# Prompt attention: query RMS norm and gain folded into rotary tables, transposed keys and the score reduction

A Trainium2 kernel in raw Bass, reviewed for correctness before it was run.

## The reference

~~~python
import jax, jax.numpy as jnp
from jax import lax
import numpy as np
D_MODEL = 1024
BATCH = 1
SEQ = 1024
DEPTH = 1
DEC_BATCH = 8
DEC_SEQ = 8
PAST_LEN = 1024
PAGE_SIZE = 128
C_CONV = D_MODEL // 2
HEAD_DIM = 64
N_HEADS = D_MODEL // (2 * HEAD_DIM)
N_KV_HEADS = N_HEADS // 2
GROUP = N_HEADS // N_KV_HEADS
N_IDX_HEADS = 16
IDX_DIM = 64
TOPK_MAX = 256
Q_BLOCK = 128
CONV_WIDTH = 31
ROPE_THETA = 500000.0
ROPE_FRACTION = 4
D_MIX = C_CONV + N_HEADS * HEAD_DIM
D_FF = -(-(8 * D_MODEL) // (3 * 256)) * 256
IN_SPLIT_SIZES = (C_CONV, C_CONV, N_HEADS * HEAD_DIM, N_KV_HEADS * HEAD_DIM,
                  N_KV_HEADS * HEAD_DIM, N_IDX_HEADS * IDX_DIM, IDX_DIM)
D_IN = sum(IN_SPLIT_SIZES) + N_IDX_HEADS
kernel_name = 'hymba_conformer_dsa_decoder_step'
def rms_norm(x, g, eps=1e-6):
    xf = x.astype(jnp.float32)
    y = xf * lax.rsqrt(jnp.mean(xf * xf, axis=-1, keepdims=True) + eps)
    return (y * g.astype(jnp.float32)).astype(x.dtype)
def layer_norm(x, g, b, eps=1e-5):
    xf = x.astype(jnp.float32)
    mu = jnp.mean(xf, axis=-1, keepdims=True)
    xc = xf - mu
    y = xc * lax.rsqrt(jnp.mean(xc * xc, axis=-1, keepdims=True) + eps)
    return (y * g.astype(jnp.float32) + b.astype(jnp.float32)).astype(x.dtype)
def rope_partial(x, pos):
    rd = x.shape[-1] // ROPE_FRACTION
    half = rd // 2
    inv_freq = ROPE_THETA ** (-jnp.arange(half, dtype=jnp.float32) / half)
    ang = pos.astype(jnp.float32)[:, None] * inv_freq[None, :]
    cos = jnp.cos(ang)[:, None, :]
    sin = jnp.sin(ang)[:, None, :]
    xr = x[..., :rd].astype(jnp.float32)
    x1, x2 = xr[..., :half], xr[..., half:]
    rot = jnp.concatenate([x1 * cos - x2 * sin, x2 * cos + x1 * sin], axis=-1)
    return jnp.concatenate([rot.astype(x.dtype), x[..., rd:]], axis=-1)
def mixer_inputs(x, pos, norm_g, w_in, q_norm_g, k_norm_g):
    B, T, _ = x.shape
    h = rms_norm(x, norm_g)
    z = jnp.einsum('btd,de->bte', h, w_in)
    offs = np.cumsum(IN_SPLIT_SIZES).tolist()
    u_val, u_gate, q, k, v, qi, ki, wi = jnp.split(z, offs, axis=-1)
    u = u_val * jax.nn.sigmoid(u_gate)
    q = rope_partial(rms_norm(q.reshape(B, T, N_HEADS, HEAD_DIM), q_norm_g), pos)
    k = rope_partial(rms_norm(k.reshape(B, T, N_KV_HEADS, HEAD_DIM), k_norm_g), pos)
    v = v.reshape(B, T, N_KV_HEADS, HEAD_DIM)
    qi = rope_partial(qi.reshape(B, T, N_IDX_HEADS, IDX_DIM), pos)
    ki = rope_partial(ki[:, :, None, :], pos)[:, :, 0, :]
    wi = wi * ((N_IDX_HEADS * IDX_DIM) ** -0.5)
    return u, q, k, v, qi, ki, wi
def conv_mixer(u, past_u, dw_w, dw_b, ln_g, ln_b):
    full = jnp.concatenate([past_u, u], axis=1)
    y = lax.conv_general_dilated(full, dw_w[:, None, :], window_strides=(1,), padding='VALID',
                                 dimension_numbers=('NWC', 'WIO', 'NWC'),
                                 feature_group_count=C_CONV) + dw_b
    y = jax.nn.silu(layer_norm(y, ln_g, ln_b))
    return y, full[:, -(CONV_WIDTH - 1):]
def indexer_topk(qi, wi, ki, q_pos, topk):
    s = jnp.einsum('bthd,bsd->bths', qi.astype(jnp.float32), ki.astype(jnp.float32))
    score = jnp.einsum('bths,bth->bts', jax.nn.relu(s), wi.astype(jnp.float32))
    key_pos = jnp.arange(ki.shape[1], dtype=jnp.int32)
    causal = key_pos[None, :] <= q_pos[:, None]
    score = jnp.where(causal[None], score, -jnp.inf)
    _, sel = lax.top_k(score, topk)
    valid = sel <= q_pos[None, :, None]
    return sel, valid
def sparse_attend(q, k_sel, v_sel, valid):
    B, T = q.shape[:2]
    qg = q.reshape(B, T, N_KV_HEADS, GROUP, HEAD_DIM).astype(jnp.float32)
    s = jnp.einsum('btgrd,btkgd->btgrk', qg, k_sel.astype(jnp.float32)) * (HEAD_DIM ** -0.5)
    s = jnp.where(valid[:, :, None, None, :], s, -jnp.inf)
    p = jax.nn.softmax(s, axis=-1)
    o = jnp.einsum('btgrk,btkgd->btgrd', p, v_sel.astype(jnp.float32))
    return o.reshape(B, T, N_HEADS * HEAD_DIM).astype(q.dtype)
def prompt_attention(q, k, v, qi, wi, ki, topk):
    B, S = q.shape[:2]
    nb = S // Q_BLOCK
    bidx = jnp.arange(B)[:, None, None]
    def to_blocks(a):
        return jnp.moveaxis(a.reshape(B, nb, Q_BLOCK, *a.shape[2:]), 1, 0)
    def one_block(args):
        qb, qib, wib, pos_b = args
        sel, valid = indexer_topk(qib, wib, ki, pos_b, topk)
        return sparse_attend(qb, k[bidx, sel], v[bidx, sel], valid)
    pos = jnp.arange(S, dtype=jnp.int32).reshape(nb, Q_BLOCK)
    out = lax.map(one_block, (to_blocks(q), to_blocks(qi), to_blocks(wi), pos))
    return jnp.moveaxis(out, 0, 1).reshape(B, S, N_HEADS * HEAD_DIM)
def sample_attention(layer, q, k_new, v_new, qi, wi, ki_new, q_pos,
                     cache_k, cache_v, cache_idx_k, page_table, topk):
    DB, T = q.shape[:2]
    past = page_table.shape[1] * PAGE_SIZE
    bidx = jnp.arange(DB)[:, None, None]
    ki_past = cache_idx_k[layer, page_table].reshape(DB, past, IDX_DIM)
    ki_all = jnp.concatenate([ki_past, ki_new.astype(ki_past.dtype)], axis=1)
    sel, valid = indexer_topk(qi, wi, ki_all, q_pos, topk)
    in_past = (sel < past)[..., None, None]
    sp = jnp.minimum(sel, past - 1)
    phys = page_table[bidx, sp // PAGE_SIZE]
    off = sp % PAGE_SIZE
    sn = jnp.clip(sel - past, 0, T - 1)
    k_sel = jnp.where(in_past, cache_k[layer, phys, off], k_new[bidx, sn])
    v_sel = jnp.where(in_past, cache_v[layer, phys, off], v_new[bidx, sn])
    return sparse_attend(q, k_sel, v_sel, valid)
def merge_and_ffn(x, conv_out, attn_out, w_out, ffn_norm_g, w_gate, w_up, w_down):
    mix = jnp.concatenate([conv_out, attn_out.astype(conv_out.dtype)], axis=-1)
    x = x + jnp.einsum('bte,ed->btd', mix, w_out)
    h = rms_norm(x, ffn_norm_g)
    f = jax.nn.silu(jnp.einsum('btd,df->btf', h, w_gate)) * jnp.einsum('btd,df->btf', h, w_up)
    return x + jnp.einsum('btf,fd->btd', f, w_down)
def setup_inputs(seed: int = 0) -> dict:
    key = jax.random.key(seed)
    ks = jax.random.split(key, 24)
    f32 = jnp.float32
    n_pages = PAST_LEN // PAGE_SIZE
    n_used = DEC_BATCH * n_pages
    n_pool = n_used + n_used // 4
    def nrm(k, shape, scale=1.0):
        return jax.random.normal(k, shape, f32) * scale
    page_table = jax.random.permutation(ks[0], n_pool)[:n_used].reshape(DEC_BATCH, n_pages).astype(jnp.int32)
    return {
        'x_prompt': nrm(ks[1], (BATCH, SEQ, D_MODEL)),
        'x_sample': nrm(ks[2], (DEC_BATCH, DEC_SEQ, D_MODEL)),
        'cache_k': nrm(ks[3], (DEPTH, n_pool, PAGE_SIZE, N_KV_HEADS, HEAD_DIM)),
        'cache_v': nrm(ks[4], (DEPTH, n_pool, PAGE_SIZE, N_KV_HEADS, HEAD_DIM)),
        'cache_idx_k': nrm(ks[5], (DEPTH, n_pool, PAGE_SIZE, IDX_DIM)),
        'state_conv': nrm(ks[6], (DEPTH, DEC_BATCH, CONV_WIDTH - 1, C_CONV), 0.5),
        'page_table': page_table,
        'attn_norm_g': 1.0 + nrm(ks[7], (DEPTH, D_MODEL), 0.1),
        'w_in': nrm(ks[8], (DEPTH, D_MODEL, D_IN), D_MODEL ** -0.5),
        'q_norm_g': 1.0 + nrm(ks[9], (DEPTH, HEAD_DIM), 0.1),
        'k_norm_g': 1.0 + nrm(ks[10], (DEPTH, HEAD_DIM), 0.1),
        'conv_dw_w': nrm(ks[11], (DEPTH, CONV_WIDTH, C_CONV), CONV_WIDTH ** -0.5),
        'conv_dw_b': nrm(ks[12], (DEPTH, C_CONV), 0.01),
        'conv_ln_g': 1.0 + nrm(ks[13], (DEPTH, C_CONV), 0.1),
        'conv_ln_b': nrm(ks[14], (DEPTH, C_CONV), 0.01),
        'w_out': nrm(ks[15], (DEPTH, D_MIX, D_MODEL), D_MIX ** -0.5),
        'ffn_norm_g': 1.0 + nrm(ks[16], (DEPTH, D_MODEL), 0.1),
        'w_gate': nrm(ks[17], (DEPTH, D_MODEL, D_FF), D_MODEL ** -0.5),
        'w_up': nrm(ks[18], (DEPTH, D_MODEL, D_FF), D_MODEL ** -0.5),
        'w_down': nrm(ks[19], (DEPTH, D_FF, D_MODEL), D_FF ** -0.5),
    }
def reference(x_prompt, x_sample, cache_k, cache_v, cache_idx_k, state_conv, page_table,
              attn_norm_g, w_in, q_norm_g, k_norm_g, conv_dw_w, conv_dw_b, conv_ln_g, conv_ln_b,
              w_out, ffn_norm_g, w_gate, w_up, w_down):
    B, S = x_prompt.shape[:2]
    DB, T = x_sample.shape[:2]
    past = page_table.shape[1] * PAGE_SIZE
    topk_p = min(TOPK_MAX, S // 4)
    topk_s = min(TOPK_MAX, (past + T) // 4)
    pos_p = jnp.arange(S, dtype=jnp.int32)
    pos_s = past + jnp.arange(T, dtype=jnp.int32)
    xp, xs = x_prompt, x_sample
    kp_l, vp_l, ip_l, cp_l, ks_l, vs_l, is_l, cs_l = [], [], [], [], [], [], [], []
    for l in range(DEPTH):
        u, q, k, v, qi, ki, wi = mixer_inputs(xp, pos_p, attn_norm_g[l], w_in[l], q_norm_g[l], k_norm_g[l])
        zero_buf = jnp.zeros((B, CONV_WIDTH - 1, C_CONV), u.dtype)
        conv_out, conv_state = conv_mixer(u, zero_buf, conv_dw_w[l], conv_dw_b[l], conv_ln_g[l], conv_ln_b[l])
        attn_out = prompt_attention(q, k, v, qi, wi, ki, topk_p)
        xp = merge_and_ffn(xp, conv_out, attn_out, w_out[l], ffn_norm_g[l], w_gate[l], w_up[l], w_down[l])
        kp_l.append(k); vp_l.append(v); ip_l.append(ki); cp_l.append(conv_state)
        u, q, k, v, qi, ki, wi = mixer_inputs(xs, pos_s, attn_norm_g[l], w_in[l], q_norm_g[l], k_norm_g[l])
        conv_out, conv_state = conv_mixer(u, state_conv[l].astype(u.dtype), conv_dw_w[l], conv_dw_b[l],
                                          conv_ln_g[l], conv_ln_b[l])
        attn_out = sample_attention(l, q, k, v, qi, wi, ki, pos_s, cache_k, cache_v, cache_idx_k,
                                    page_table, topk_s)
        xs = merge_and_ffn(xs, conv_out, attn_out, w_out[l], ffn_norm_g[l], w_gate[l], w_up[l], w_down[l])
        ks_l.append(k); vs_l.append(v); is_l.append(ki); cs_l.append(conv_state)
    return (xp, xs,
            jnp.stack(kp_l), jnp.stack(vp_l), jnp.stack(ip_l), jnp.stack(cp_l),
            jnp.stack(ks_l), jnp.stack(vs_l), jnp.stack(is_l), jnp.stack(cs_l))
_drawn_inputs = setup_inputs
def setup_inputs(seed=0):
    import zlib
    import numpy as np
    out = dict(_drawn_inputs(seed))
    spreads = {}
    factors = {'q_norm_g': 5.734, 'conv_dw_b': 6.399, 'conv_ln_b': 8.0}
    for name, (base, spread) in spreads.items():
        noise = np.random.default_rng([zlib.crc32(name.encode()), seed]).standard_normal(out[name].shape)
        drawn = base * np.exp(spread * noise) if base else spread * noise
        out[name] = __import__('jax').numpy.asarray(drawn.astype(out[name].dtype))
    for name, factor in factors.items():
        out[name] = (out[name] * factor).astype(out[name].dtype)
    return out
~~~

## The kernel before

This version passed the check below.

Parts that the change does not touch are left out, as marked.

~~~python
from contextlib import ExitStack
import numpy as np
import concourse.bass as bass
from concourse import mybir
F32 = mybir.dt.float32
F32R = mybir.dt.float32r
BF16 = mybir.dt.bfloat16
I32 = mybir.dt.int32
ALU = mybir.AluOpType
ACT = mybir.ActivationFunctionType
AX_X = mybir.AxisListType.X
P = 128
D = 1024
S = 1024
NS, TS = 8, 8
PAST, PAGE = 1024, 128
NPG = PAST // PAGE
C = 512
NH, NKV, HD = 8, 4, 64
NI, ID = 16, 64
TOPK = 256
W = 31
F = 2816
KT = D // P
CT = C // P
SR = NS * TS
ROWS = S + SR
NT = S // P + 1
SAMPLE = NT - 1
SKEYS = PAST + TS
FIRST = TOPK // P
NSEL = S // P - FIRST
U_VAL, U_GATE, Q_AT, KV_AT = 0, C, 2 * C, 2 * C + NH * HD
QI_AT = KV_AT + 2 * NKV * HD
KI_AT = QI_AT + NI * ID
KIW = ID + NI
FAR = -2.0e38
TAKEN = -3.0e38
DROP = -1.0e30
RMS_EPS, LN_EPS = 1e-6, 1e-5
RAW, SLOTS = 2, 6
N_KIW, N_U, N_QI, N_KV, N_Q, N_OUT, N_FFN = 0, 1, 9, 17, 21, 25, 33
FG = F // P // 2
BLOCKS = [(0, 384), (384, 768), (768, ROWS)]
ALL = [SAMPLE] + list(range(S // P))
SEL = [SAMPLE] + list(range(FIRST, S // P))
CHUNKS = [[], SEL, SEL, ALL, ALL, ALL, ALL]
NX1 = 7
BASE = [sum(len(c) for c in CHUNKS[:i]) for i in range(8)]
COUNT_ACT = (2, 4)
COUNT_DVE = tuple(k for k in range(NSEL) if k not in COUNT_ACT)
HALVINGS = 11
CONV_HEADS = 45
LN_AT = (46, 48, 50, 55, 57, 58, 63, 65, 66)
U_TAPS = (0, 16, 33, 48, 52)
QI_TAPS = {0: 59, 2: 74, 7: 80, 9: 93}
EARLY = 3
# ... lines 58 to 65 left out
def dve_parts(n):
    return max(0, n + 1 - 4 * NH)
def mask_at(t):
    return sum((j + 1) * P for j in range(t))
K_ID, K_TRI, K_COS, K_SIN = 0, P, 2 * P, 2 * P + NT * 16
K_M = K_SIN + NT * 16
K_E = K_M + SR
K_NEW = K_E + P
K_GQ = K_NEW + TS
K_GK = K_GQ + HD
K_CW = K_GK + HD
K_CB = K_CW + CT * W
K_LG = K_CB + CT
K_LB = K_LG + CT
K_IOTA = K_LB + CT
K_FEW = K_IOTA + 8
K_END = K_FEW + NSEL + 1
def shape_constants():
    f = np.zeros((P, K_END), np.float32)
    f[:, K_ID:K_ID + P] = np.eye(P)
    after = np.arange(P)[None, :] > np.arange(P)[:, None]
    f[:, K_TRI:K_TRI + P] = np.where(after, FAR, 0.0)
    half = HD // 8
    inv = (500000.0 ** (-np.arange(half, dtype=np.float32) / half)).astype(np.float32)
    pos = np.arange(S, dtype=np.float32).reshape(S // P, P).T
    pos = np.concatenate([pos, np.zeros((P, 1), np.float32)], 1)
    pos[:SR, SAMPLE] = PAST + np.arange(SR) % TS
    ang = (pos[:, :, None] * inv).astype(np.float32).astype(np.float64)
    cos, sin = np.cos(ang), np.sin(ang)
# ... lines 95 to 109 left out
def decoder_program(nc, A, O):
    ctx = ExitStack()
    with ctx:
        def sb(name, shape, dt=F32):
            return ctx.enter_context(nc.sbuf_tensor(name, shape, dt))
        def sem(name):
            return ctx.enter_context(nc.semaphore(name))
        hi_t = sb("hi_t", [P, KT, ROWS], F32R)
        lo_t = sb("lo_t", [P, KT, ROWS], F32R)
        w_base = (nc.sbuf_base + 31) // 32 * 32
        w_hi = sb("w_hi", [P, SLOTS, D], F32R)
        w_lo = sb("w_lo", [P, SLOTS, D], F32R)
        w_raw = sb("w_raw", [P, RAW, D])
        kf = sb("kf", [P, K_END])
        kb = sb("kb", [P, P + NS * SR], BF16)
        ident_r = sb("ident_r", [P, P], F32R)
        half_neg = sb("half_neg", [P, 4 * NT])
        ms = sb("ms", [P, 2 * NT])
        rs = sb("rs", [P, 2 * NT])
        hs = sb("hs", [P, 4, 8])
        rt = sb("rt", [P, 2, SAMPLE * 16])
        wi_tok = sb("wi_tok", [P, NT, NI])
        wts = sb("wts", [NI, SR])
        kin_t = sb("kin_t", [P, SR])
        m8 = sb("m8", [P, 8])
        ones = sb("ones", [P, P])
        stat = sb("stat", [P, 2, 16])
        mx = sb("mx", [P, 2])
        rinv = sb("rinv", [P, 8])
        lnr = sb("lnr", [P, NT])
        pages = sb("pages", [1, NS * NPG], I32)
        s_lo = sb("s_lo", [P, NSEL + 1])
        s_hi = sb("s_hi", [P, NSEL + 1])
        s_w = sb("s_w", [P, HALVINGS, NSEL + 1])
        s_mid = sb("s_mid", [P, NSEL + 1])
        s_cnt = sb("s_cnt", [P, NSEL + 1])
        s_few = sb("s_few", [P, NSEL + 1])
        s_up = sb("s_up", [P, NSEL + 1])
        s_add = sb("s_add", [P, NSEL + 1])
        s_m8 = sb("s_m8", [P, NSEL + 1, 8])
# ... lines 150 to 192 left out
        PU = W - 1
# ... lines 194 to 231 left out
        q_scr = nc.dram_tensor("q_scratch", [NT, P, NH * HD], F32, kind="Internal").ap()
        u_scr = nc.dram_tensor("u_scratch", [P, CT - EARLY, PU + S], F32, kind="Internal").ap()
        us_scr = nc.dram_tensor("us_scratch", [P, CT, NS * (PU + TS)], F32, kind="Internal").ap()
        y_scr = nc.dram_tensor("y_scratch", [P, EARLY, S], F32, kind="Internal").ap()
        ps = ctx.enter_context(nc.psum_tensor("ps", [P, 8, 512], F32))
        def wide(b, n, r=slice(0, P)):
            return ps[r, b:b + -(-n // 512), :].rearrange("p a b -> p (a b)")[:, 0:n]
        consts_in = sem("consts_in")
# ... lines 240 to 321 left out
        lnd_ready = sem("lnd_ready")
        lnb_mm = sem("lnb_mm")
        yn_ready = sem("yn_ready")
        swish_done = sem("swish_done")
        mixc_hi = sem("mixc_hi")
        mixc_lo = sem("mixc_lo")
        q_in = [sem(f"q_in{i}") for i in range(2)]
        qt_ps = sem("qt_ps")
        qt_ready = sem("qt_ready")
        qt_lo = sem("qt_lo")
        qk_done = sem("qk_done")
        sm_done = sem("sm_done")
        nmax = sem("nmax")
        exp_done = sem("exp_done")
        pt_ps = sem("pt_ps")
        pt_act = sem("pt_act")
        pt_dve = sem("pt_dve")
        pv_done = sem("pv_done")
        o_ready = sem("o_ready")
        ot_ps = sem("ot_ps")
        mixa_hi = sem("mixa_hi")
        mixa_lo = sem("mixa_lo")
        sk_in = [sem(f"sk_in{i}") for i in range(2)]
        sv_in = [sem(f"sv_in{i}") for i in range(2)]
        vn_in = sem("vn_in")
# ... lines 347 to 378 left out
            t = FIRST + k
            keys = (t + 1) * P
            return acc[:, acc_at(t):acc_at(t) + keys], mneg[:, mask_at(t):mask_at(t) + keys], P
        def count_place(k):
            if k == NSEL:
                return smcnt[:, :]
            t = FIRST + k
            return mcnt[:, mask_at(t):mask_at(t) + (t + 1) * P]
        def half_of(b):
            return slice(b % 2 * ID, (b % 2 + 1) * ID)
        def u_bank(s):
            return (s + 2) % 8
        def page_numbers(queue, b):
            return [queue.value_load(pages[0:1, b * NPG + j:b * NPG + j + 1], min_val=0, max_val=ck.shape[0] - 1)
                    for j in range(NPG)]
        def load_values(queue, b, page):
            if b >= 2:
                queue.wait_ge(spv_done, b - 1)
            for j in range(NPG):
                queue.dma_start(v_b[b % 2][:, j, :],
                                A["cache_v"][bass.ds(page[j], 1)].rearrange("o s c -> s (o c)")
                                ).then_inc(sv_in[b % 2], 16)
        block = ctx.enter_context(nc.Block())
        @block.sync
        def _(sp):
# ... lines 404 to 434 left out
            load_x(0)
            sp.dma_start(gbc[:, :], A["attn_norm_g"].broadcast_to([P, D])).then_inc(g_in, 16)
            load_x(1)
            load_x(2)
            sp.dma_start(kf[:, :], A["kf"]).then_inc(consts_in, 16)
            sp.dma_start(pages[:, :], A["page_table"]).then_inc(consts_in, 16)
            sp.dma_start(kb[:, :], A["kb"]).then_inc(consts_in, 16)
# ... lines 442 to 526 left out
            sp.dma_start(x1[0:SR, SAMPLE, :], A["x_sample"]).then_inc(x1_in, 16)
            sp.dma_start(gbc1[:, :], A["ffn_norm_g"].broadcast_to([P, D])).then_inc(g_in, 16)
            gv = A["w_gate"].rearrange("(k p) f -> p k f", p=P)
            uv = A["w_up"].rearrange("(k p) f -> p k f", p=P)
# ... lines 531 to 546 left out
        def _(pool):
            pool.memset(half_neg[:, :], -0.5).then_inc(pool_step, 1)
            pool.memset(ones[:, :], 1.0 / C).then_inc(consts_made, 1)
            def width(n):
                return KT * KIW if n == 0 else D
# ... lines 552 to 559 left out
            def split(n):
# ... lines 561 to 566 left out
                pool.tensor_tensor(w_lo[:, n % SLOTS, 0:w], w_raw[:, n % RAW, 0:w],
                                   w_hi[:, n % SLOTS, 0:w].bitcast(F32), ALU.subtract).then_inc(split_lo, 1)
            def row_rs(q, r, width_):
                pool.wait_ge(ms_ready, q + 1)
                pool.tensor_scalar(rs[0:r, q:q + 1], ms[0:r, q:q + 1], 1.0 / width_, RMS_EPS,
                                   ALU.mult, ALU.add).then_inc(pool_step, 1)
                pool.wait_ge(pool_step, q + 2)
                pool.tensor_tensor(rs[0:r, q:q + 1], rs[0:r, q:q + 1], half_neg[0:r, 0:1],
                                   ALU.pow).then_inc(rs_ready, 1)
            def key_inverses():
                pool.wait_ge(head_ms, 1)
                m = SAMPLE * NKV
                pool.tensor_tensor(hk[:, 1, 0:m], hk[:, 0, 0:m], half_neg[:, 0:m], ALU.pow)
                pool.tensor_tensor(hk[0:SR, 1, m:], hk[0:SR, 0, m:], half_neg[0:SR, 0:NKV], ALU.pow).then_inc(head_rs, 1)
            def query_inverses(o):
                r = rows_of(ALL[o])
                pool.wait_ge(head_ms, o + 2)
                pool.tensor_tensor(hs[0:r, 2 + o % 2, :], hs[0:r, o % 2, :], half_neg[0:r, 0:NH], ALU.pow
                                   ).then_inc(head_rs, 1)
            for o in range(NT):
                row_rs(o, rows_of(ALL[o]), D)
                if o in (2, 5):
                    split(o // 3)
            for n in range(2, 20):
                split(n)
            pool.wait_ge(y_out, 16 * EARLY)
            pool.memset(w_all[:, :, :], 0.0).then_inc(consts_made, 1)
            for i in range(NSEL):
                pool.wait_ge(qs_hi, i + 1)
                pool.tensor_tensor(qs_tok[:, :, ID:], qi_tok[:, i, :].rearrange("p (h d) -> p h d", d=ID),
                                   qs_tok[:, :, 0:ID].bitcast(F32), ALU.subtract).then_inc(qs_lo, 1)
            pool.wait_ge(acc_done, NSEL * (NI + 1))
            for n in range(20, 25):
                split(n)
            key_inverses()
            for o in range(NT):
                query_inverses(o)
            pool.wait_ge(head_rs, NT + 1)
            pool.wait_ge(kt_ps, 1)
            for b in range(2):
                for kh in range(2):
                    other = slice((1 - kh) * HD, (2 - kh) * HD)
                    pool.memset(q_st[other, b, 1, kh].bitcast(F32), 0.0).then_inc(q_zero, 1)
            for k in range(len(BLOCKS)):
                pool.wait_ge(lnv_ready, k + 1)
                pool.tensor_tensor(lnr[:, 3 * k:3 * k + 3], lnr[:, 3 * k:3 * k + 3], half_neg[:, 0:3],
                                   ALU.pow).then_inc(lnr_ready, 1)
            pool.wait_ge(mixc_lo, len(BLOCKS))
            pool.wait_ge(mixa_lo, S // P)
# ... lines 616 to 625 left out
            with pool.Fori(0, FG - 1) as g:
                for j in range(6):
# ... lines 628 to 639 left out
                    pool.tensor_tensor(w_lo[:, slot, :], w_raw[:, raw, :], w_hi[:, slot, :].bitcast(F32),
                                       ALU.subtract).then_inc(split_lo, 1)
        @block.tensor
        def _(pe):
# ... lines 644 to 739 left out
            pe.wait_ge(kit_ready, 7)
            pe.matmul(ps[:, 5, 0:SR], kf[0:NI, K_E:K_E + P], wts[:, :], start=True, stop=True).then_inc(wx_done, 1)
            pe.wait_ge(wall_ready, 1)
            pe.wait_ge(ki_lo_ready, 2)
# ... lines 744 to 775 left out
            KB = [(0, 512), (512, 1024), (1024, SKEYS)]
# ... lines 777 to 815 left out
            NA = NH * (S // P)
# ... lines 817 to 996 left out
            with pe.Fori(0, FG) as g:
# ... lines 998 to 1010 left out
                for t in range(NT):
# ... lines 1012 to 1015 left out
                    for nh in range(2):
                        pe.wait_ge(y_added, g * (2 * NT) + (1 + max(0, 2 * t + nh - 1)))
                        for c in range(2):
                            n = N_FFN + 4 + c
# ... lines 1020 to 1025 left out
        def _(act):
# ... lines 1027 to 1031 left out
            def square_rows(q, src, junk, r):
                if q > 0:
                    act.wait_ge(ms_ready, q)
                act.activation(junk[0:r, :], src, ACT.Square, accum_out=ms[0:r, q:q + 1]).then_inc(ms_ready, 1)
            def take_hi(q):
                t = ALL[q % NT]
# ... lines 1038 to 1101 left out
            def take_index_queries(i, part):
                act.wait_ge(qit_ps, 2 * i + part + 1)
                act.activation(qs_t[i % 2][:, 8 * part:8 * part + 8, :],
                               wide(6, 1024).rearrange("p (j c) -> p j c", j=8), ACT.Copy).then_inc(qit_ready, 1)
            split_index_queries(0)
            take_index_queries(0, 0)
            take_index_queries(0, 1)
            for i in range(NSEL):
                keys = (FIRST + i + 1) * P
                for h in range(NI):
                    n = i * NI + h
                    act.wait_ge(idx_mm, n + 1)
                    if n >= 3:
                        act.wait_ge(acc_done, added(n - 3))
                    act.activation(rl3[n % 3][:, 0:keys], wide(2 * (n % 3), keys), ACT.Relu).then_inc(relu_done, 1)
                    if i + 1 < NSEL:
                        if h == 0:
# ... lines 1119 to 1136 left out
            def sample_relu(b):
                act.wait_ge(sidx_mm, b + 1)
                if b >= 2:
                    act.wait_ge(sw_mm, b - 1)
                act.activation(rl[:, b % 2, :], wide(6 * (b % 2), PAST), ACT.Relu).then_inc(srelu_done, 1)
            def take_keys_values(o):
                t = CHUNKS[3][o]
# ... lines 1144 to 1150 left out
            for i in range(HALVINGS):
                act.wait_ge(sel_mid, i + 1)
                for k in COUNT_ACT:
                    work, place, r = select_tile(k)
                    act.activation(count_place(k), work, ACT.Sign, bias=s_mid[0:r, k:k + 1], scale=-1.0,
                                   accum_out=s_cnt[0:r, k:k + 1]).then_inc(sel_cnt, 1)
                if i + 2 < NS:
                    sample_relu(i + 2)
# ... lines 1159 to 1167 left out
            for o in range(NT + 1):
                if o < NT:
# ... lines 1170 to 1181 left out
                    if o > 0:
                        act.wait_ge(head_ms, o + 1)
                    act.activation(hsq[0:r, :], qs, ACT.Square).then_inc(proj_evac, 1)
                if o > 0:
                    r = rows_of(ALL[o - 1])
                    act.wait_ge(q_ready, o)
                    act.dma_start(q_scr[ALL[o - 1], 0:r, :], qst[0:r, (o - 1) % 3, :]).then_inc(q_out[(o - 1) % 3], 16)
                if o == 1:
                    act.wait_ge(k_ready, 1)
                    act.dma_start(O["k_prompt"].rearrange("(t p) d -> p t d", p=P), k_tok[:, 0:SAMPLE, :]).then_inc(stores, 16)
                    act.dma_start(O["k_sample"], k_tok[0:SR, SAMPLE, :]).then_inc(stores, 16)
                    act.dma_start(O["v_prompt"].rearrange("(t p) d -> p t d", p=P), v_tok[:, 0:SAMPLE, :]).then_inc(stores, 16)
                    act.dma_start(O["v_sample"].rearrange("b t c -> (b t) c"), v_tok[0:SR, SAMPLE, :]).then_inc(stores, 16)
            act.wait_ge(kt_ps, 1)
            for p in range(2):
                for kh in range(2):
                    half = slice(kh * HD, (kh + 1) * HD)
                    act.activation(k_st[half, 2 * p + kh, :], wide(2 * p, S, half), ACT.Copy).then_inc(kt_ready, 1)
            act.activation(k_t[:, :, :], ps[:, 4, 0:2 * SR].rearrange("p (a c) -> p a c", a=2), ACT.Copy
                           ).then_inc(kt_ready, 1)
            NA = NH * (S // P)
            def take_queries(i):
                act.wait_ge(qt_ps, i + 1)
                src = ps[:, 7, :].rearrange("p (j c) -> p j c", j=4)
                if i == S // P:
                    act.activation(q_t[:, :, :], src[:, :, 0:SR], ACT.Copy).then_inc(qt_ready, 1)
                    return
                for there in range(2):
                    for kh in range(2):
                        to = slice((1 - kh if there == 0 else kh) * HD, (2 - kh if there == 0 else kh + 1) * HD)
                        ins = act.activation(q_st[to, i % 2, 0, kh], src[kh * HD:(kh + 1) * HD], ACT.Copy)
                ins.then_inc(qt_ready, 1)
            def exps(n):
                i = n // NH
                keys = (i + 1) * P
                act.wait_ge(nmax, n + 1)
                act.activation(sm[:, n % 4, 0:keys], sm[:, n % 4, 0:keys], ACT.Exp, bias=stat[:, 0, n % 16:n % 16 + 1],
                               scale=HD ** -0.5, accum_out=stat[:, 1, n % 16:n % 16 + 1]).then_inc(exp_done, 1)
            def take_weights(n):
                keys = (n // NH + 1) * P
                act.wait_ge(pt_ps, n + 1)
                if n >= 2:
                    act.wait_ge(pv_done, n - 1)
                act.activation(pt[:, n % 2, 0:min(keys, 512)], ps[:, 4, 0:min(keys, 512)], ACT.Copy
                               ).then_inc(pt_act, 1)
            def take_outputs(i):
                act.wait_ge(ot_ps, i + 1)
                act.activation(hi_t[:, CT:KT, cols_of(i)], ps[:, 7, :].rearrange("p (j c) -> p j c", j=4), ACT.Copy
                               ).then_inc(mixa_hi, 1)
            def layer_norm_step(v):
# ... lines 1232 to 1276 left out
            for pr in range(NS // 2):
# ... lines 1278 to 1281 left out
                act.activation(p_s[:, :], wide(0, SKEYS), ACT.Exp, bias=stat[:, 0, 0:1], scale=HD ** -0.5,
                               accum_out=stat[:, 1, 0:1]).then_inc(sexp_done, 1)
                act.wait_ge(spt_ps, pr + 1)
                if pr > 0:
# ... lines 1286 to 1308 left out
            with act.Fori(0, FG) as g:
                for m in range(7):
                    if m < 6:
                        a, z = BLOCKS[m % 3]
                        act.wait_ge(gate_mm, g * 6 + (m + 1))
                        act.wait_ge(f_ready, g * 6 + (1 + max(0, m - 1)))
                        act.activation(sg[:, m % 2, 0:z - a], ps[:, m % 3, 0:z - a], ACT.Silu).then_inc(silu_f, 1)
                    if m > 0:
# ... lines 1317 to 1323 left out
        def _(dve):
# ... lines 1325 to 1335 left out
            def take_lo(q):
# ... lines 1337 to 1345 left out
                ins.then_inc(lo_ready, 1)
            def rope(x, cos, sin, t1, t2):
                dve.tensor_tensor(t1, x[:, :, 0:16], cos, ALU.mult)
                dve.tensor_tensor(t2[:, :, 0:8], x[:, :, 8:16], sin[:, :, 0:8], ALU.mult)
# ... lines 1350 to 1376 left out
            def conv_taps(first, last):
                for q in range(first, last):
# ... lines 1379 to 1387 left out
                    else:
                        dve.wait_ge(tap_done, q)
                        dve.scalar_tensor_tensor(yp, up, w, yp, ALU.mult, ALU.add).then_inc(tap_done, 1)
            def sample_taps(ct, half):
                ys = y[:, ct, S:ROWS].rearrange("p (b t) -> p b t", b=NS)
# ... lines 1393 to 1399 left out
                link(dve.tensor_tensor(tap_p[:, :, :, :], window, taps, ALU.mult))
                dve.tensor_reduce(ys[:, bs, :], tap_p[:, :, :, :], AX_X, ALU.add).then_inc(stap_done, 1)
                if half == 1:
                    dve.wait_ge(stap_done, 3 * ct + 2)
                    dve.tensor_scalar(ys, ys, kf[:, K_CB + ct:K_CB + ct + 1], None, ALU.add).then_inc(stap_done, 1)
            for ct in range(CT):
                new = us[:, ct, :].rearrange("p (b w) -> p b w", b=NS)[:, :, PU:]
# ... lines 1407 to 1436 left out
            for half in range(2):
                dve.tensor_tensor(ki_ll[half * ID:(half + 1) * ID, :], wide(6, S, slice(0, ID)),
                                  ki_hh[0:ID, :].bitcast(F32), ALU.subtract).then_inc(ki_lo_ready, 1)
            dve.wait_ge(u_out, 32)
            dve.wait_ge(y_out, 16 * EARLY)
# ... lines 1442 to 1447 left out
            for i in range(NSEL):
# ... lines 1449 to 1451 left out
                for h in range(NI):
# ... lines 1453 to 1456 left out
                    if h == 0:
                        dve.tensor_scalar(acc[:, a0:a0 + t * P], src[:, 0:t * P], w, None, ALU.mult)
                        dve.scalar_tensor_tensor(acc[:, a0 + t * P:a0 + keys], src[:, t * P:keys], w,
                                                 kf[:, K_TRI:K_TRI + P], ALU.mult, ALU.add).then_inc(acc_done, 1)
                    elif h == 1:
                        dve.wait_ge(qs_lo, i + 1)
                        dve.tensor_scalar(odd, src[:, 0:keys], w, None, ALU.mult).then_inc(acc_done, 1)
                    else:
                        mine = odd if h % 2 else even
                        dve.wait_ge(acc_done, added(n - 2))
                        dve.scalar_tensor_tensor(mine, src[:, 0:keys], w, mine, ALU.mult, ALU.add).then_inc(acc_done, 1)
                dve.wait_ge(acc_done, added(i * NI + NI - 1))
                dve.tensor_tensor(even, even, odd, ALU.add).then_inc(acc_done, 1)
            dve.memset(s_lo[:, :], 0.0)
            dve.memset(s_hi[:, :], 0.0)
# ... lines 1472 to 1475 left out
            def halve(cols, here, there, base):
# ... lines 1477 to 1484 left out
                link(ins)
                dve.tensor_tensor(s_mid[:, cols], s_lo[:, cols], s_w[:, 0, cols], ALU.add).then_inc(sel_mid, 1)
                dve.wait_ge(sel_mid, base + 1)
                for i in range(HALVINGS):
# ... lines 1489 to 1500 left out
                    if i < HALVINGS - 1:
                        link(dve.tensor_tensor(s_lo[:, cols], s_lo[:, cols], s_add[:, cols], ALU.add))
                        dve.tensor_tensor(s_mid[:, cols], s_lo[:, cols], s_w[:, i + 1, cols], ALU.add).then_inc(sel_mid, 1)
                        dve.wait_ge(sel_mid, base + i + 2)
                    else:
# ... lines 1506 to 1538 left out
            link(dve.tensor_tensor(s_few[:, :], s_few[:, :], s_lo[:, :], ALU.max))
            dve.reduce_max(s_bad[:, :], s_few[:, :], AX_X).then_inc(bad_ready, 1)
            for k in range(NSEL + 1):
                work, place, r = select_tile(k)
# ... lines 1543 to 1551 left out
            for r, t in parts:
                h = hk[r, 0, t.start * NKV:t.stop * NKV]
                ins = dve.tensor_scalar(h, h, 1.0 / HD, RMS_EPS, ALU.mult, ALU.add)
            ins.then_inc(head_ms, 1)
            dve.wait_ge(head_rs, 1)
            for r, t in parts:
                n = (t.stop - t.start) * NKV
# ... lines 1559 to 1567 left out
            for r, t in parts:
                nt = t.stop - t.start
                cos, sin = (kf[r, c + 16 * t.start:c + 16 * t.stop].rearrange("p (t d) -> p t d", d=16)
                            for c in (K_COS, K_SIN))
                x = k_tok[r, t, :].rearrange("p t (h d) -> p t h d", d=HD)
                t1, t2 = (rt_k[r, i, t.start * NKV * 16:t.stop * NKV * 16].rearrange("p (t h d) -> p t h d", t=nt, h=NKV)
                          for i in range(2))
                for h in range(NKV):
                    dve.tensor_tensor(t1[:, :, h, :], x[:, :, h, 0:16], cos, ALU.mult)
                    dve.tensor_tensor(t2[:, :, h, 0:8], x[:, :, h, 8:16], sin[:, :, 0:8], ALU.mult)
                    ins = dve.tensor_tensor(t2[:, :, h, 8:16], x[:, :, h, 0:8], sin[:, :, 8:16], ALU.mult)
                link(ins)
                for h in range(NKV):
                    ins = dve.tensor_tensor(x[:, :, h, 0:16], t1[:, :, h, :], t2[:, :, h, :], ALU.add)
            ins.then_inc(k_ready, 1)
            for o in range(NT):
                t = ALL[o]
                r = rows_of(t)
                x = qst[0:r, o % 3, :].rearrange("p (h d) -> p h d", d=HD)
                dve.wait_ge(proj_evac, BASE[4] + o + 1)
                link(dve.tensor_reduce(hs[0:r, o % 2, :], hsq[0:r, :].rearrange("p (h d) -> p h d", d=HD), AX_X, ALU.add))
                dve.tensor_scalar(hs[0:r, o % 2, :], hs[0:r, o % 2, :], 1.0 / HD, RMS_EPS,
                                  ALU.mult, ALU.add).then_inc(head_ms, 1)
                dve.wait_ge(head_rs, o + 2)
                link(dve.tensor_tensor(x, x, hs[0:r, 2 + o % 2, :].unsqueeze(2).broadcast_to([r, NH, HD]), ALU.mult))
                link(dve.tensor_tensor(x, x, kf[0:r, K_GQ:K_GQ + HD].unsqueeze(1).broadcast_to([r, NH, HD]), ALU.mult))
                if o > 0:
                    dve.wait_ge(q_ready, o)
                rope_tile(x, t, NH).then_inc(q_ready, 1)
            dve.wait_ge(flag_in, 16)
            link(dve.reduce_max(s_row[:, P:P + 1], s_row[:, 0:P], AX_X))
            link(dve.tensor_copy(s_flag[:, :], s_row[:, P:P + 1]))
            again = dve.value_load(s_flag[0:1, 0:1], min_val=0, max_val=1)
            with dve.If(again > 0):
                base = 0
                for k in range(NSEL + 1):
                    work, place, r = select_tile(k)
                    with dve.Fori(0, TOPK // 8) as i:
                        dve.max(m8[0:r, :], work).then_inc(round_done, 1)
                        dve.wait_ge(round_done, 2 * i + (base + 1))
                        dve.sem_inc(fence_dve, 1)
                        dve.match_replace(work, m8[0:r, :], work, TAKEN).then_inc(round_done, 1)
                        dve.wait_ge(round_done, 2 * i + (base + 2))
                    base += 2 * (TOPK // 8) + 1
                    dve.tensor_scalar(place, work, TAKEN, DROP, ALU.not_equal, ALU.mult).then_inc(round_done, 1)
                dve.wait_ge(round_done, base)
            for t in range(FIRST):
                if t > 0:
                    dve.memset(mneg[:, mask_at(t):mask_at(t) + t * P], 0.0)
                dve.tensor_copy(mneg[:, mask_at(t) + t * P:mask_at(t + 1)], kb[:, 0:P]).then_inc(masks_ready, 1)
            link(dve.memset(s_lo[:, :], 0.0))
            dve.sem_inc(masks_ready, 1)
            for g in range(NKV):
                half, other = (slice(x * HD, (x + 1) * HD) for x in (g % 2, 1 - g % 2))
                dve.wait_ge(kt_ready, g + 1)
                dve.tensor_tensor(k_st[other, g, :], wide(2 * (g // 2), S, half),
                                  k_st[half, g, :].bitcast(F32), ALU.subtract).then_inc(kt_lo, 1)
            NA = NH * (S // P)
            def mask_scores(n):
                i = n // NH
                keys = (i + 1) * P
                dve.wait_ge(qk_done, n + 1)
                if n >= 4:
                    dve.wait_ge(pt_ps, n - 3)
                if n == 0:
                    dve.wait_ge(proj_done, BASE[5])
                dve.tensor_tensor_reduce(sm[:, n % 4, 0:keys], wide(2 * (n % 2), keys),
                                         mneg[:, mask_at(i):mask_at(i) + keys], 1.0, -3.0e38, ALU.add, ALU.max,
                                         mx[:, n % 2:n % 2 + 1]).then_inc(sm_done, 1)
                dve.wait_ge(sm_done, n + 1)
                if n >= 16:
                    dve.wait_ge(exp_done, n - 15)
                dve.tensor_scalar(stat[:, 0, n % 16:n % 16 + 1], mx[:, n % 2:n % 2 + 1], -(HD ** -0.5), None, ALU.mult
                                  ).then_inc(nmax, 1)
            def take_weights(n):
                keys = (n // NH + 1) * P
                if keys <= 512:
                    return
                dve.wait_ge(pt_ps, n + 1)
                dve.wait_ge(pv_done, n - 1)
                dve.tensor_copy(pt[:, n % 2, 512:keys], ps[:, 5, 0:keys - 512]).then_inc(pt_dve, 1)
            def query_lows(i):
                dve.wait_ge(qt_ready, i + 1)
                for kh in range(2):
                    half = slice(kh * HD, (kh + 1) * HD)
                    ins = dve.tensor_tensor(q_st[half, i % 2, 1, kh],
# ... lines 1654 to 1656 left out
            def outputs(i):
                dve.wait_ge(exp_done, NH * (i + 1))
                link(dve.reciprocal(rinv[:, :], stat[:, 1, i % 2 * NH:(i % 2 + 1) * NH]))
                dve.wait_ge(pv_done, NH * (i + 1))
                if i > 0:
                    dve.wait_ge(ot_ps, i)
                dve.tensor_tensor(o_tok[:, :].rearrange("p (h d) -> p h d", d=HD),
                                  ps[:, 6, :].rearrange("p (h d) -> p h d", d=HD),
                                  rinv[:, :].unsqueeze(2).broadcast_to([P, NH, HD]), ALU.mult).then_inc(o_ready, 1)
            def lows(i):
                dve.wait_ge(mixa_hi, i + 1)
                dve.tensor_tensor(lo_t[:, CT:KT, cols_of(i)], ps[:, 7, :].rearrange("p (j c) -> p j c", j=4),
                                  hi_t[:, CT:KT, cols_of(i)].bitcast(F32), ALU.subtract).then_inc(mixa_lo, 1)
            def layer_norm_step(v):
                k = v // 3
# ... lines 1672 to 1677 left out
                elif v % 3 == 1:
# ... lines 1679 to 1681 left out
                    full = slice(3 * k, min(3 * k + 3, SAMPLE))
                    dve.tensor_scalar(lnr[:, full], ps[:, 7, full], LN_EPS, None, ALU.add).then_inc(lnv_ready, 1)
                    dve.wait_ge(lnr_ready, k + 1)
                    if k > 0:
# ... lines 1686 to 1735 left out
            for pr in range(NS // 2):
                dve.wait_ge(sqk_done, pr + 1)
                link(dve.reduce_max(mx[:, 0:1], wide(0, SKEYS), AX_X))
                dve.tensor_scalar(stat[:, 0, 0:1], mx[:, 0:1], -(HD ** -0.5), None, ALU.mult).then_inc(smax, 1)
                dve.wait_ge(sexp_done, pr + 1)
                link(dve.reciprocal(rinv[:, 0:1], stat[:, 1, 0:1]))
                dve.wait_ge(spv_done, 2 * pr + 2)
                if pr > 0:
                    dve.wait_ge(sot_ps, pr)
                dve.tensor_scalar(o_s[:, :], ps[:, 6, 0:NKV * HD], rinv[:, 0:1], None, ALU.mult).then_inc(so_ready, 1)
            dve.wait_ge(sot_ready, NS // 2)
            for h in range(NH):
# ... lines 1748 to 1753 left out
            dve.tensor_tensor(lo_t[:, CT:KT, cols_of(SAMPLE)], mix_s[:, :, :],
                              hi_t[:, CT:KT, cols_of(SAMPLE)].bitcast(F32), ALU.subtract).then_inc(mixs_lo, 1)
            def norm_x1(o):
                t = ALL[o]
# ... lines 1758 to 1760 left out
            for n in range(2 * NT):
# ... lines 1762 to 1764 left out
                xs = x1[0:r, t, c * 512:(c + 1) * 512]
                dve.tensor_tensor(xs, xs, ps[0:r, 4 if t == SAMPLE else t, :], ALU.add).then_inc(x1_ready, 1)
                if n == NT + 4:
                    dve.wait_ge(g_in, 32)
# ... lines 1769 to 1776 left out
            with dve.Fori(0, FG) as g:
                def take_f_lo(m):
# ... lines 1779 to 1781 left out
                    dve.tensor_tensor(f_lo[:, c, a:z], ff[:, m % 2, 0:z - a], f_hi[:, c, a:z].bitcast(F32),
                                      ALU.subtract).then_inc(f_lo_ready, 1)
                def add_down(t, nh):
                    r = rows_of(t)
                    dve.wait_ge(down_mm, g * (2 * NT) + (2 * t + nh + 2))
                    xs = x1[0:r, t, nh * 512:(nh + 1) * 512]
                    dve.tensor_tensor(xs, xs, ps[0:r, 6 + nh, :], ALU.add).then_inc(y_added, 1)
                for m in range(6):
                    a, z = BLOCKS[m % 3]
# ... lines 1791 to 1806 left out
_OUTS = [
# ... lines 1808 to 1813 left out
def kernel(**inputs):
    import ml_dtypes
    import concourse.bacc as bacc
    from concourse.bass_utils import run_bass_kernel_spmd
    a = {k: np.asarray(v) for k, v in inputs.items()}
    pool = a["cache_k"].shape[1]
    f, b = shape_constants()
    def spread(row, at, kf):
        kf[:, at:at + row.size] = row.reshape(1, -1)
    def by_channel(x):
        return x.reshape(-1, CT, P).transpose(2, 1, 0).reshape(P, -1)
    spread(a["q_norm_g"][0], K_GQ, f)
    spread(a["k_norm_g"][0], K_GK, f)
    f[:, K_CW:K_CB] = by_channel(a["conv_dw_w"][0])
    f[:, K_CB:K_LG] = by_channel(a["conv_dw_b"][0])
    f[:, K_LG:K_LB] = by_channel(a["conv_ln_g"][0])
    f[:, K_LB:K_IOTA] = by_channel(a["conv_ln_b"][0])
    arrays = {
        "x_prompt": a["x_prompt"][0], "x_sample": a["x_sample"].reshape(SR, D),
        "cache_kt": a["cache_k"][0].reshape(pool, PAGE, NKV * HD).transpose(0, 2, 1),
        "cache_v": a["cache_v"][0].reshape(pool, PAGE, NKV * HD),
        "cache_it": a["cache_idx_k"][0].transpose(0, 2, 1),
        "state_t": a["state_conv"][0].transpose(2, 0, 1), "state": a["state_conv"][0],
        "page_table": a["page_table"].reshape(1, -1),
        "attn_norm_g": a["attn_norm_g"], "ffn_norm_g": a["ffn_norm_g"],
# ... lines 1839 to 1843 left out
    A = {k: nc.dram_tensor(f"in_{k}", v.shape, mybir.dt.from_np(v.dtype), kind="ExternalInput").ap()
         for k, v in arrays.items()}
    O = {k: nc.dram_tensor(f"out_{k}", s, F32, kind="ExternalOutput").ap() for k, s, _ in _OUTS}
# ... lines 1847 to 1850 left out
~~~

## The change

For the prompt tiles the kernel stops normalizing queries token by token. The q gain on the 16 rotary dims is multiplied once into the cosine and sine tables, and the gain on the other 48 dims is applied to the transposed keys as they leave PSUM. The per-head inverse root, negated, becomes the per-row scale of the fused mask-add and reduce. That reduce now yields the negated maximum directly as the exponent's bias, which saves one Vector instruction per head as well as the two full-width query multiplies. Sample rows keep explicit normalization, and the spent `hk` buffer stores all 72 scale columns in place of `hs`.

~~~diff
--- before.py
+++ after.py
@@ -78,9 +78,11 @@
 K_LG = K_CB + CT
 K_LB = K_LG + CT
 K_IOTA = K_LB + CT
 K_FEW = K_IOTA + 8
-K_END = K_FEW + NSEL + 1
+K_GQC = K_FEW + NSEL + 1
+K_END = K_GQC + 1
+ROT = 16
 def shape_constants():
     f = np.zeros((P, K_END), np.float32)
     f[:, K_ID:K_ID + P] = np.eye(P)
     after = np.arange(P)[None, :] > np.arange(P)[:, None]
@@ -125,17 +127,16 @@
         ident_r = sb("ident_r", [P, P], F32R)
         half_neg = sb("half_neg", [P, 4 * NT])
         ms = sb("ms", [P, 2 * NT])
         rs = sb("rs", [P, 2 * NT])
-        hs = sb("hs", [P, 4, 8])
         rt = sb("rt", [P, 2, SAMPLE * 16])
         wi_tok = sb("wi_tok", [P, NT, NI])
         wts = sb("wts", [NI, SR])
         kin_t = sb("kin_t", [P, SR])
         m8 = sb("m8", [P, 8])
         ones = sb("ones", [P, P])
         stat = sb("stat", [P, 2, 16])
-        mx = sb("mx", [P, 2])
+        mx = sb("mx", [P, 1])
         rinv = sb("rinv", [P, 8])
         lnr = sb("lnr", [P, NT])
         pages = sb("pages", [1, NS * NPG], I32)
         s_lo = sb("s_lo", [P, NSEL + 1])
@@ -330,9 +331,9 @@
         qt_ready = sem("qt_ready")
         qt_lo = sem("qt_lo")
         qk_done = sem("qk_done")
         sm_done = sem("sm_done")
-        nmax = sem("nmax")
+        head_pow = sem("head_pow")
         exp_done = sem("exp_done")
         pt_ps = sem("pt_ps")
         pt_act = sem("pt_act")
         pt_dve = sem("pt_dve")
@@ -387,8 +388,13 @@
         def half_of(b):
             return slice(b % 2 * ID, (b % 2 + 1) * ID)
         def u_bank(s):
             return (s + 2) % 8
+        def head_scale(i, h):
+            j = NH * i + (h // 4) * 4 + (h % 2) * 2 + h // 2 % 2
+            return hk[:, :, :].rearrange("p a b -> p (a b)")[:, j:j + 1]
+        def tile_scales(t):
+            return hk[0:rows_of(t), :, :].rearrange("p a b -> p (a b)")[:, NH * t:NH * (t + 1)]
         def page_numbers(queue, b):
             return [queue.value_load(pages[0:1, b * NPG + j:b * NPG + j + 1], min_val=0, max_val=ck.shape[0] - 1)
                     for j in range(NPG)]
         def load_values(queue, b, page):
@@ -578,12 +584,18 @@
                 m = SAMPLE * NKV
                 pool.tensor_tensor(hk[:, 1, 0:m], hk[:, 0, 0:m], half_neg[:, 0:m], ALU.pow)
                 pool.tensor_tensor(hk[0:SR, 1, m:], hk[0:SR, 0, m:], half_neg[0:SR, 0:NKV], ALU.pow).then_inc(head_rs, 1)
             def query_inverses(o):
-                r = rows_of(ALL[o])
+                t = ALL[o]
+                x = tile_scales(t)
                 pool.wait_ge(head_ms, o + 2)
-                pool.tensor_tensor(hs[0:r, 2 + o % 2, :], hs[0:r, o % 2, :], half_neg[0:r, 0:NH], ALU.pow
-                                   ).then_inc(head_rs, 1)
+                power = pool.tensor_tensor(x, x, half_neg[0:rows_of(t), 0:NH], ALU.pow)
+                if t == SAMPLE:
+                    power.then_inc(head_rs, 1)
+                else:
+                    power.then_inc(head_pow, 1)
+                    pool.wait_ge(head_pow, o)
+                    pool.tensor_scalar(x, x, -1.0, None, ALU.mult).then_inc(head_rs, 1)
             for o in range(NT):
                 row_rs(o, rows_of(ALL[o]), D)
                 if o in (2, 5):
                     split(o // 3)
@@ -1195,9 +1207,10 @@
             act.wait_ge(kt_ps, 1)
             for p in range(2):
                 for kh in range(2):
                     half = slice(kh * HD, (kh + 1) * HD)
-                    act.activation(k_st[half, 2 * p + kh, :], wide(2 * p, S, half), ACT.Copy).then_inc(kt_ready, 1)
+                    act.activation(k_st[half, 2 * p + kh, :], wide(2 * p, S, half), ACT.Copy,
+                                   scale=kf[half, K_GQC:K_GQC + 1]).then_inc(kt_ready, 1)
             act.activation(k_t[:, :, :], ps[:, 4, 0:2 * SR].rearrange("p (a c) -> p a c", a=2), ACT.Copy
                            ).then_inc(kt_ready, 1)
             NA = NH * (S // P)
             def take_queries(i):
@@ -1213,11 +1226,11 @@
                 ins.then_inc(qt_ready, 1)
             def exps(n):
                 i = n // NH
                 keys = (i + 1) * P
-                act.wait_ge(nmax, n + 1)
+                act.wait_ge(sm_done, n + 1)
                 act.activation(sm[:, n % 4, 0:keys], sm[:, n % 4, 0:keys], ACT.Exp, bias=stat[:, 0, n % 16:n % 16 + 1],
-                               scale=HD ** -0.5, accum_out=stat[:, 1, n % 16:n % 16 + 1]).then_inc(exp_done, 1)
+                               scale=-1.0, accum_out=stat[:, 1, n % 16:n % 16 + 1]).then_inc(exp_done, 1)
             def take_weights(n):
                 keys = (n // NH + 1) * P
                 act.wait_ge(pt_ps, n + 1)
                 if n >= 2:
@@ -1579,19 +1592,29 @@
                 link(ins)
                 for h in range(NKV):
                     ins = dve.tensor_tensor(x[:, :, h, 0:16], t1[:, :, h, :], t2[:, :, h, :], ALU.add)
             ins.then_inc(k_ready, 1)
+            dve.wait_ge(k_ready, 1)
+            cos, sin = (kf[:, c:c + 16 * NT].rearrange("p (t d) -> p t d", d=16) for c in (K_COS, K_SIN))
+            gain = kf[:, K_GQ:K_GQ + ROT].unsqueeze(1).broadcast_to([P, NT, ROT])
+            dve.tensor_tensor(cos, cos, gain, ALU.mult)
+            dve.tensor_tensor(sin[:, :, 0:8], sin[:, :, 0:8], gain[:, :, 8:16], ALU.mult)
+            link(dve.tensor_tensor(sin[:, :, 8:16], sin[:, :, 8:16], gain[:, :, 0:8], ALU.mult))
             for o in range(NT):
                 t = ALL[o]
                 r = rows_of(t)
                 x = qst[0:r, o % 3, :].rearrange("p (h d) -> p h d", d=HD)
                 dve.wait_ge(proj_evac, BASE[4] + o + 1)
-                link(dve.tensor_reduce(hs[0:r, o % 2, :], hsq[0:r, :].rearrange("p (h d) -> p h d", d=HD), AX_X, ALU.add))
-                dve.tensor_scalar(hs[0:r, o % 2, :], hs[0:r, o % 2, :], 1.0 / HD, RMS_EPS,
-                                  ALU.mult, ALU.add).then_inc(head_ms, 1)
-                dve.wait_ge(head_rs, o + 2)
-                link(dve.tensor_tensor(x, x, hs[0:r, 2 + o % 2, :].unsqueeze(2).broadcast_to([r, NH, HD]), ALU.mult))
-                link(dve.tensor_tensor(x, x, kf[0:r, K_GQ:K_GQ + HD].unsqueeze(1).broadcast_to([r, NH, HD]), ALU.mult))
+                scales = tile_scales(t)
+                link(dve.tensor_reduce(scales, hsq[0:r, :].rearrange("p (h d) -> p h d", d=HD), AX_X, ALU.add))
+                if t == SAMPLE:
+                    dve.tensor_scalar(scales, scales, 1.0 / HD, RMS_EPS, ALU.mult, ALU.add).then_inc(head_ms, 1)
+                    dve.wait_ge(head_rs, 2)
+                    link(dve.tensor_tensor(x, x, scales.unsqueeze(2).broadcast_to([r, NH, HD]), ALU.mult))
+                    link(dve.tensor_tensor(x[:, :, ROT:], x[:, :, ROT:], kf[0:r, K_GQ + ROT:K_GQ + HD].unsqueeze(1).broadcast_to(
+                        [r, NH, HD - ROT]), ALU.mult))
+                else:
+                    dve.tensor_scalar(scales, scales, HD * RMS_EPS, None, ALU.add).then_inc(head_ms, 1)
                 if o > 0:
                     dve.wait_ge(q_ready, o)
                 rope_tile(x, t, NH).then_inc(q_ready, 1)
             dve.wait_ge(flag_in, 16)
@@ -1619,10 +1642,10 @@
             dve.sem_inc(masks_ready, 1)
             for g in range(NKV):
                 half, other = (slice(x * HD, (x + 1) * HD) for x in (g % 2, 1 - g % 2))
                 dve.wait_ge(kt_ready, g + 1)
-                dve.tensor_tensor(k_st[other, g, :], wide(2 * (g // 2), S, half),
-                                  k_st[half, g, :].bitcast(F32), ALU.subtract).then_inc(kt_lo, 1)
+                dve.scalar_tensor_tensor(k_st[other, g, :], wide(2 * (g // 2), S, half), kf[half, K_GQC:K_GQC + 1],
+                                         k_st[half, g, :].bitcast(F32), ALU.mult, ALU.subtract).then_inc(kt_lo, 1)
             NA = NH * (S // P)
             def mask_scores(n):
                 i = n // NH
                 keys = (i + 1) * P
@@ -1630,16 +1653,15 @@
                 if n >= 4:
                     dve.wait_ge(pt_ps, n - 3)
                 if n == 0:
                     dve.wait_ge(proj_done, BASE[5])
-                dve.tensor_tensor_reduce(sm[:, n % 4, 0:keys], wide(2 * (n % 2), keys),
-                                         mneg[:, mask_at(i):mask_at(i) + keys], 1.0, -3.0e38, ALU.add, ALU.max,
-                                         mx[:, n % 2:n % 2 + 1]).then_inc(sm_done, 1)
-                dve.wait_ge(sm_done, n + 1)
+                if n % NH == 0:
+                    dve.wait_ge(head_rs, i + 3)
                 if n >= 16:
                     dve.wait_ge(exp_done, n - 15)
-                dve.tensor_scalar(stat[:, 0, n % 16:n % 16 + 1], mx[:, n % 2:n % 2 + 1], -(HD ** -0.5), None, ALU.mult
-                                  ).then_inc(nmax, 1)
+                dve.tensor_tensor_reduce(sm[:, n % 4, 0:keys], wide(2 * (n % 2), keys),
+                                         mneg[:, mask_at(i):mask_at(i) + keys], head_scale(i, n % NH), 3.0e38,
+                                         ALU.add, ALU.min, stat[:, 0, n % 16:n % 16 + 1]).then_inc(sm_done, 1)
             def take_weights(n):
                 keys = (n // NH + 1) * P
                 if keys <= 512:
                     return
@@ -1822,8 +1844,9 @@
         kf[:, at:at + row.size] = row.reshape(1, -1)
     def by_channel(x):
         return x.reshape(-1, CT, P).transpose(2, 1, 0).reshape(P, -1)
     spread(a["q_norm_g"][0], K_GQ, f)
+    f[:, K_GQC] = np.tile(np.concatenate([np.ones(ROT, np.float32), a["q_norm_g"][0][ROT:]]), 2)
     spread(a["k_norm_g"][0], K_GK, f)
     f[:, K_CW:K_CB] = by_channel(a["conv_dw_w"][0])
     f[:, K_CB:K_LG] = by_channel(a["conv_dw_b"][0])
     f[:, K_LG:K_LB] = by_channel(a["conv_ln_g"][0])
~~~

## The check

The check is the build for the chip, then a run in the instruction-level simulator with its race detector on. The run must end, and the outputs must be finite and agree with the reference within bounds. The ways it can end:

A. it passes
B. a data race: two accesses to the same memory (SBUF, PSUM or DRAM) that nothing orders, a PSUM bank conflict among them
C. a semaphore race: a wait that different increments can meet, or an increment or clear that is not ordered with a wait and can change what the wait sees
D. deadlock or hang: instructions wait on each other for ever, whether the build finds the cycle, the simulator stops, or the run times out
E. NaN or inf turns up in an output or on the way
F. wrong values: finite, but they differ from the reference by more than the check allows
G. a read of memory that was never written or still holds another tile's data, or an access out of bounds
H. the build refuses the kernel: no space, an operand or instruction that the hardware rules do not allow, or a check of the builder such as low-precision accumulation
I. the chip stops the program with an error

## The review, before the run

**Algebra.** The old score factor was `HD**-0.5 * (sum/HD + eps)**-0.5`, which equals `(sum + HD*eps)**-0.5`. The new code adds `HD * RMS_EPS`, raises to -0.5 and multiplies by -1. `sm` therefore holds the negated score, the `min` reduce gives minus the maximum, and `scale=-1.0` with that bias gives `exp(s - max)`. The mask is added before the scale. With a sum near 64, `DROP` becomes about +1.25e29, which stays below the 3.0e38 seed, and its exponential is 0.

**Rotary gain.** `cos` takes g[0:16]. `sin[0:8]` multiplies x[8:16] and takes g[8:16]; `sin[8:16]` multiplies x[0:8] and takes g[0:8]. All three are right. The tables are rewritten after `dve.wait_ge(k_ready, 1)`, and the index rotations precede selection in Vector order. The last write is linked before any query rotation.

**Keys.** `K_GQC` is ones(16) then g[16:], tiled twice, so partition `kh*64+d` gets dim d. The high part is Copy with a pointer scale. The low part is `(k*g) - hi` with the same column, and scalar and SBUF tensor both start at `half`. `k_t`, the cache keys and the stored `k_tok` stay unscaled, which matches the fully normalized sample queries.

**Semaphores.**
- `head_ms`: 1 for keys, then o+2 per tile, as Pool and ScalarE expect.
- `head_rs`: 1 for keys, 2 for the sample tile, o+2 for prompt tiles, total 10 = `NT + 1`. Prompt tile i is o = i+1, so `wait_ge(head_rs, i + 3)` is exact.
- `head_pow`: one increment for each o >= 1, so `wait_ge(head_pow, o)` is exact and orders Pool's in-place read after write.
- No cycle: for prompt tiles Vector no longer waits on Pool before posting the next `head_ms`.

**Score buffers.** The reduce writes `stat[:, 0, n % 16]` only after `exp_done >= n-15`, which means exps(n-16) has read it. `sm[:, n % 4]` is still guarded by `pt_ps >= n-3`. `exps` now waits on `sm_done`, posted by the instruction that writes both the row and the bias. The sample phase uses only `mx[:, 0:1]`, so a width of 1 suffices.

**hk reuse.** It holds 2 × 36 = 72 columns = 9 tiles × 8 heads. Pool's key reads end at `head_rs` 1, and Vector's reads of the key inverses precede the first `tile_scales` write. `head_scale` reads columns 0..63, all written on 128 rows; the sample tile writes 64..71 on 64 rows. The new lifetime runs to the last prompt score, where it used to end at key normalization. The definition of `hk` is not shown. If it is overlaid on an attention buffer, the scales would be overwritten. This place deserves the least trust.

**Head order.** `head_scale` maps h to 0,2,1,3,4,6,5,7. The zeroed half of the low queries needs each head in the half of its KV head's parity, so pairs (0,2),(1,3),(4,6),(5,7) must share a transpose block. The formula is that block and half. It is right if `qst` is already in that order, or if the scores are issued in it. If the swap happens between `q_scr` and the transposes with natural score order, the values would be wrong. The formula looks traced from the PE loop.

**Builder.** `tensor_tensor_reduce` now gets a [P,1] pointer as its scale. The Trainium skill page "VectorE: DVE Perf Modes" describes [P,1] operands as ordinary scalars, but this builder's acceptance is not shown. ScalarE takes a per-partition pointer scale. `K_END` moved by one, so any hidden slice `K_FEW:K_END` would become 8 wide rather than 7. Space is fine: `hs` frees 128 bytes and `kf` grows by 4.

No visible line breaks; the remaining doubts rest on code not shown.

A 0.62, B 0.08, C 0.02, D 0.02, E 0.01, F 0.12, G 0.02, H 0.10, I 0.01

Forecast: A.

## The result

The version passed the check. It also gave the right result on a Trainium2 chip.

## Why

The pass settles the whole, and the chip run agrees. No part was left out and run separately, so each slip below is reasoned and not run.

**The score arithmetic.** `scales` receives the sum of squares plus `HD * RMS_EPS`. Pool raises it to -0.5 and multiplies by -1.0. That equals the old factor `HD ** -0.5` times the inverse root of the mean, negated. The reduce `ALU.add, ALU.min` then leaves minus the row maximum in `stat[:, 0, n % 16:n % 16 + 1]`, and `exps` applies it with `scale=-1.0`.

This needs the mask added before the scale. The old call passed 1.0, so it could not show that order. If the scale came first, a masked entry would stay near -1e30, win the `min` and get weight 1. The right result therefore supports add first, scale second. A seed left at -3.0e38 would have won every `min` as well.

**Bias slots.** The reduce now writes the bias itself, so `dve.wait_ge(exp_done, n - 15)` moved in front of it. At n = 16 it demands one finished exponential, the last reader of slot 0. Left behind the reduce, as it stood before, it would no longer have guarded the write. The `pt_ps` wait in front, which asks for the transposes of n - 4, would still have covered it if the TensorE loop, not shown, transposes a row only after its exponential. `exps` waits on `sm_done`, which the same instruction posts for both the row and the bias.

**Scales that live longer.** In the query loop Vector no longer waits for Pool on prompt tiles, and the scales are needed until the scores. The old `hs` had two slots per kind, so keeping it would have let later tiles overwrite scales not yet used. `tile_scales` gives each tile its own eight columns, 72 in all.

The first write there goes to columns 64 to 71, which held key inverses. Vector has already passed `dve.wait_ge(k_ready, 1)` by then. Pool's key reads ended before it posted the first `head_rs`.

**Counts.** `head_rs` is 1 after the keys, 2 after the sample tile and o + 2 after each prompt tile. Prompt tile i is processed at o = i + 1, so `dve.wait_ge(head_rs, i + 3)` is exact. The total is 10, which is what `pool.wait_ge(head_rs, NT + 1)` asks for. Writing i + 2 would have asked only for the scales of the tile processed before. Whether a fault would have followed is not visible: Pool zeroes parts of `q_st` only after `head_rs` reaches 10, and the wait on `q_zero` is in code not shown. On Pool, `pool.wait_ge(head_pow, o)` orders the in-place multiply after the power.

**Gain in exactly one place.** Rotary dims take it through `cos` and `sin`; the sine halves take the crossed gain halves. Other dims take it through `K_GQC`, which holds ones for the first 16. The high and the low parts of `k_st` use the same column; scaling only one of them would have broken the split. Sample queries get only `x[:, :, ROT:]` multiplied, since their tables already carry the rest. Their keys in `k_t` stay plain, and so does the stored `k_tok`.

**Head order.** `head_scale` maps 0..7 to 0, 2, 1, 3, 4, 6, 5, 7. A wrong permutation would give heads each other's softmax temperature. The result indicates that the map matches the order of the scores.

**What stays open.** The run does not show how close the errors came to the bounds. It does not show whether the `again > 0` branch ran, nor what speed was gained. That the storage under `hk` is not reused before the last prompt score rests on the clean run, not on a visible line.

## On a chip

Same-engine reads after writes need care on silicon: the Trainium skill page "VectorE: DVE Perf Modes" reports measured cases on the Vector engine that read stale data when nothing is placed between the two instructions. The new code uses `link` or a semaphore wait for its dependent steps, and here the chip gave the right result. That result shows correctness as run; timing is not shown.

## The review in hindsight

The forecast A was right. It rested on the algebra, on the count "Prompt tile i is o = i+1, so `wait_ge(head_rs, i + 3)` is exact", and on the checks that the slot wait now precedes the reduce and that the key phase is done with the columns of `hk` before they are rewritten.

One step was thinner than it read: "The mask is added before the scale." It was stated as known, yet the old call used a scale of 1.0, under which either order gives the same number. It deserved to be listed as an assumption that the whole masked softmax hangs on, with a share of the chance for F. The result bears it out.

Head order and the storage under `hk` were rightly kept as doubts. The 0.10 on H was likewise reasonable, since nothing visible showed a pointer accepted as that scale.

## What to carry to other kernels

When a normalization is moved past a product, follow each factor to every consumer and check that it is applied exactly once, including to both halves of a high and low split and to the paths that keep the old scheme. When a fused instruction takes over a write, move the wait that guarded the old write in front of it. When a wait between producer and consumer is dropped, check that the buffer has a slot for every value now alive at once. An argument that used to be 1.0 proves nothing about where the operation applies it.
